# A change to a kernel

A Trainium2 kernel in raw Bass. Each change is traced through the code before it is run; then its result is given, and at the end why.

## The inputs

From the reference program:

~~~python
D_MODEL = 1024
BATCH = 1
SEQ = 256
DEPTH = 1
CHUNK = 64
N_META = 16
Q_BLOCK = 128
HEAD_DIM = 64
ROPE_DIM = HEAD_DIM // 4
ROPE_THETA = 500000.0
SB_HEADS = 8
DSA_HEADS = 8
KV_LATENT = 128
NOPE_DIM = HEAD_DIM - ROPE_DIM
IDX_HEADS = 8
IDX_DIM = 64
TOPK_MAX = 256
N_GROUPS = 4
EXP_PER_GROUP = 8
N_EXPERTS = N_GROUPS * EXP_PER_GROUP
TOP_E = 2
D_EXPERT = 512
EXPERT_BLOCK = 128
NORM_EPS = 1e-6
SB_W = SB_HEADS * HEAD_DIM
DSA_W = DSA_HEADS * HEAD_DIM
SPLITS = (SB_W, SB_W, SB_W, DSA_W, KV_LATENT, ROPE_DIM, IDX_HEADS * IDX_DIM, IDX_DIM, IDX_HEADS, D_MODEL, D_MODEL)
IN_WIDTH = 3 * SB_W + DSA_W + KV_LATENT + ROPE_DIM + IDX_HEADS * IDX_DIM + IDX_DIM + IDX_HEADS + 2 * D_MODEL
DEPTH_2 = 2
PAD = Q_BLOCK - N_META
N_A_LAYERS = DEPTH_2 // 2
N_B_LAYERS = DEPTH_2 - N_A_LAYERS
RMS_EPS = 1e-6
GN_EPS = 1e-5
ROPE_THETA_2 = 10000.0
MASK_VALUE = -1e30
RET_HEADS = 4
RET_QK_DIM = D_MODEL // RET_HEADS
RET_V_DIM = 2 * D_MODEL // RET_HEADS
MLA_HEADS = 8
def setup_inputs(seed=0):
    out = dict(first_inputs(seed))
    for name, value in second_inputs(seed + 1).items():
        if name != "x":
            out[name + "_2"] = value
    return out
def setup_inputs(seed=0):
    import zlib
    import numpy as np
    out = dict(_drawn_inputs(seed))
    spreads = {}
    factors = {'norm_ffn_g': 2.832,
     'b_group': 8.0,
     'b_router': 6.598,
     'norm_mix_g_2': 4.588,
     'norm_ffn_g_2': 4.977,
     'ret_gn_g_2': 8.0,
     'mla_norm_kv_g_2': 8.0,
     'mla_kv_a_norm_g_2': 8.0,
     'mla_q_a_norm_g_2': 8.0,
     'final_g_2': 2.786}
    for name, (base, spread) in spreads.items():
        noise = np.random.default_rng([zlib.crc32(name.encode()), seed]).standard_normal(out[name].shape)
        drawn = base * np.exp(spread * noise) if base else spread * noise
        out[name] = __import__('jax').numpy.asarray(drawn.astype(out[name].dtype))
    for name, factor in factors.items():
        out[name] = (out[name] * factor).astype(out[name].dtype)
    return out
~~~

## The kernel

This version passes the check below. Parts that the changes do not touch are left out, as marked.

~~~python
from contextlib import ExitStack
import numpy as np
import concourse.bass as bass
from concourse import mybir
F32 = mybir.dt.float32
F32R = mybir.dt.float32r
I32 = mybir.dt.int32
ALU = mybir.AluOpType
ACT = mybir.ActivationFunctionType
AX = mybir.AxisListType
P = 128
D = 1024
META = 16
SEQ = 256
T = META + SEQ
CHUNK = 64
KB = D // P
# ... lines 18 to 21 left out
NG, EPG = 4, 8
NE = NG * EPG
DE = 512
TOP_E = 2
WIN = 32
NT = SEQ // P
OVER = SEQ * TOP_E // WIN
ITEMS = NE + OVER
# ... lines 30 to 35 stand in the diff
BIG = 1e30
KEY_TILES = [(0, 128), (128, 112), (240, 32)]
KEY_COLS = [(0, 128), (128, 128), (240, 32)]
QRY_TILES = [(16, 144), (144, 272)]
# ... lines 40 to 43 left out
SLABS = ([("w_in_qa", 32), ("w_in_ka", 32), ("w_in_va", 32), ("w_in_qb", 32), ("w_in_misc", 32),
          ("w_in_qi", 32), ("w_in_ga", 32), ("w_in_ga", 32), ("w_in_gb", 32), ("w_in_gb", 32),
          ("w_up_a", 32), ("w_up_b", 32), ("w_o", 32), ("w_o", 32)]
         + [("ret_qk", 32)] * 4 + [("ret_v", 32)] * 4 + [("ret_gate", 32)] * 4 + [("ret_o", 32)] * 4
# ... lines 48 to 51 left out
FIRST_SLAB = {}
# ... lines 53 to 56 left out
MLA_KEYS = [144, T]
# ... lines 58 to 79 left out
UNIT0 = {}
FREED = []
# ... lines 82 to 84 left out
    UNIT0[_name] = len(FREED)
# ... lines 86 to 100 left out
def program(nc, a, out):
    base0 = 16512
    top = 229368
    def place(name, shape, offset, dt=F32):
        return nc.alloc_sbuf_tensor_at(name, [P] + shape, dt, offset=offset)
# ... lines 106 to 115 left out
    H, ident, ones, rot, cosw, sinw, gains, rs = fixed.values()
    R0 = at
    def raw(n):
        return RAWX if n == N_FIRST else RAW[n % 3]
    def wl_of(n):
        return WL[n % 2] if n < N_FIRST else WL[(n + 1) % 2]
    def region(name, shape, off, dt=F32):
        assert R0 + off + 4 * int(np.prod(shape)) <= top, (name, R0 + off + 4 * int(np.prod(shape)) - top)
        return place(name, shape, R0 + off, dt)
    B = 4 * T
    UH = region("UH", [KB, T], 0, F32R)
    UL = region("UL", [KB, T], 8 * B, F32R)
# ... lines 128 to 164 left out
    SMALL = region("SMALL", [96], 83584)
# ... lines 166 to 196 left out
    ro += -(-4 * (ITEMS + 1) // 32) * 32
    UMT = region("UMT", [KB, T], 55680)
    UMA = region("UMA", [T], 64384)
    RQ = region("RQ", [8, T], 17408)
# ... lines 201 to 207 stand in the diff
    ST = [region(f"ST{i}", [3, T], 3264 * i) for i in range(2)]
    RO = [region("RO_even", [4, T], 6528), region("RO_odd", [4, T], 17408)]
    RSQ = [region("RSQ_even", [4, T], 10880), region("RSQ_odd", [4, T], 26112)]
    GRS = region("GRS", [T], 15232)
    RHI = region("RHI", [16, T], 59392, F32R)
    RLO = [region(f"RLO{h}", [4, T], 34816 + 6144 * h, F32R) for h in range(RH)]
    G2 = region("G2", [KB, P], 43392)
    RS1 = region("RS1", [T], 47488)
    NACC1 = region("NACC1", [T], 48576)
    SQ3 = region("SQ3", [KB, T], 64384)
# ... lines 218 to 225 stand in the diff
    ACCQ = region("ACCQ", [T], 76544)
    RQS = region("RQS", [T], 82752)
    TH = region("TH", [FB, T], 17408, F32R)
    TL = region("TL", [FB, T], 41344, F32R)
# ... lines 230 to 255 left out
    with ExitStack() as ctx:
        def sem(name):
            return ctx.enter_context(nc.semaphore(name))
        PS = ctx.enter_context(nc.psum_tensor("PS", [P, 8, 512], F32))
        raw_full = [sem(f"raw_full{i}") for i in range(3)]
        lo_first = sem("lo_first")
        hi_done = sem("hi_done")
        lo_done = sem("lo_done")
        unit_done = sem("unit_done")
        freed = {"act": sem("freed_act"), "dve": sem("freed_dve")}
# ... lines 266 to 272 stand in the diff
        tt_mm, tt_done = sem("tt_mm"), sem("tt_done")
        sb_z, sb_l, sb_spm, sb_x, sb_e, sb_am, sb_y, sb_yh, sb_yd = (
            sem(x) for x in ("sb_z", "sb_l", "sb_spm", "sb_x", "sb_e", "sb_am", "sb_y", "sb_yh", "sb_yd"))
        ix_mm, ix_relu, ix_used, ix_neg = sem("ix_mm"), sem("ix_relu"), sem("ix_used"), sem("ix_neg")
        at_l, at_m, at_b, at_e, at_p, at_t, at_ca = (
            sem(x) for x in ("at_l", "at_m", "at_b", "at_e", "at_p", "at_t", "at_ca"))
        z_done, z_hi, z_lo = sem("z_done"), sem("z_hi"), sem("z_lo")
        rt_exp, rt_gd, rt_m = sem("rt_exp"), sem("rt_gd"), sem("rt_m")
        perm_done, tbl_done, ka_zero, diag_done = (
            sem(x) for x in ("perm_done", "tbl_done", "ka_zero", "diag_done"))
        xp_full = [sem(f"xp_full{i}") for i in range(6)]
        xd_done, xw_done, xh_done, xs_done, xt_done, xhid_done, xtr_done, xht_done, xy_done, xye_done, gt_done, xc_done = (
            sem(x) for x in ("xd_done", "xw_done", "xh_done", "xs_done", "xt_done", "xhid_done", "xtr_done",
                             "xht_done", "xy_done", "xye_done", "gt_done", "xc_done"))
        moe_hidden, moe_out, perm_half, dst_done, gt_half, slot_done = (
            sem(x) for x in ("moe_hidden", "moe_out", "perm_half", "dst_done", "gt_half", "slot_done"))
# ... lines 289 to 296 stand in the diff
        rlo_last = sem("rlo_last")
        hi_piece, lo_piece = sem("hi_piece"), sem("lo_piece")
        acc_done, rs_done, col_mm, col_done, msq_done, xm_done, g2_done, h_new, f_gate, gate_t, hg_done, out_done = (
            sem(x) for x in ("acc_done", "rs_done", "col_mm", "col_done", "msq_done", "xm_done", "g2_done",
                             "h_new", "f_gate", "gate_t", "hg_done", "out_done"))
        f_sig, f_hi, f_lo = (sem(x) for x in ("f_sig", "f_hi", "f_lo"))
        stored = sem("stored")
# ... lines 304 to 306 left out
        def gbank(g):
            return PS[:, g % 4, :]
        def sbank(s):
            return PS[:, 4 + s, :]
        @block.sync
        def _(sp):
            def load(dst, src, s):
                sp.dma_start(dst, src).then_inc(s, 16)
# ... lines 315 to 320 stand in the diff
            load(ones[:], a["c_ones"], norm_in)
            load(H[:, 4:8, :], a["h_first"][:, 4:8, :], h_in2)
            load(gains[:], a["gains"], norm_in)
            slab(0)
            load(ident[:], a["c_ident"], const_in)
            load(rot[:], a["rot_dsa"], const_in)
            load(cosw[:], a["cos_dsa"], const_in)
            load(sinw[:], a["sin_dsa"], const_in)
            for n in (1, 2):
                slab(n)
            load(SBM[:], a["sb_mask"], sb_in)
# ... lines 332 to 335 left out
            sp.wait_ge(unit_done, SLAB_UNITS[9])
# ... lines 337 to 341 left out
            sp.wait_ge(sb_yd, HEADS)
# ... lines 343 to 347 left out
            sp.wait_ge(unit_done, UNIT0["wo"])
            for name in ("RB", "DESC", "utri", "THR", "IOTA", "WRT", "EBASE", "SLOT"):
                load(small[name][:], a["m_" + name], moe_in)
            sp.wait_ge(lo_done, N_FIRST)
            expert(0, 0)
            load(XPT[2][:], a["w2"][0], xp_full[2])
            sp.wait_ge(freed["dve"], FREED[UNIT0["wo"] + 7][1])
# ... lines 355 to 359 left out
            load(sinw[:], a["sin_ret"], tab2_in)
            sp.wait_ge(nrm_done, 16)
            load(H[:, :, 0:META], a["meta2"], meta2_in)
            sp.wait_ge(tbl_done, 1)
            items = sp.value_load(TBL[0:1, ITEMS:ITEMS + 1], min_val=NE // 2, max_val=ITEMS // 2) * 2
            with sp.Fori(2, items, 2) as i:
                for s in range(2):
                    e = sp.value_load(TBL[0:1, bass.ds(i + s, 1)], min_val=0, max_val=NE - 1)
                    sp.wait_ge(xh_done, i + (s - 1))
                    expert(e, s)
                    sp.wait_ge(xy_done, i + (s - 1))
# ... lines 371 to 392 stand in the diff
            load(NEG2[:], a["neg"], mla_in)
            for n in range(FIRST_SLAB["kv_c"], len(SLABS)):
                slab(n)
            for half in range(2):
                k = slice(4 * half, 4 * half + 4)
                sp.wait_ge(out_done, 4 * (half + 1))
                load(out[:, k, :], OUT[:, k, META:], stored)
            sp.wait_ge(stored, 32)
        @block.tensor
        def _(pe):
            def bank_free(g):
                if g >= 4:
                    eng, count = FREED[g - 4]
                    pe.wait_ge(freed[eng], count)
            def product(g, n, at_, nk, xh, xl, ready={}, c0=0):
                bank_free(g)
                wh, wl = WH[n % 2], wl_of(n)
                for k in range(nk):
# ... lines 411 to 413 left out
                    for j, (w, x) in enumerate(((wh, xh), (wh, xl), (wl, xh))):
                        mm = pe.matmul(gbank(g)[:, c0:T], w[:, c:c + P], x(k)[:, c0:],
                                       start=(k == 0 and j == 0), stop=(k == nk - 1 and j == 2))
                mm.then_inc(unit_done, 1)
            def slab_ready(n):
                pe.wait_ge(lo_done, n + 1)
            def token_major(g, n, nk, width, col, xh, xl, t0):
                bank_free(g)
                for k in range(nk):
                    c = k * width + col
# ... lines 424 to 429 stand in the diff
                if n < P:
                    return pe.matmul(dst, src, ident[0:m, 0:m], start=first, stop=True, skip_group_check=True)
                return pe.matmul(dst, src, ident[0:m, 0:m], start=first, stop=True, is_transpose=True,
                                 skip_group_check=True)
            def norm_step(sq, k, nb, c0=0):
                summed[0] += 1
                pe.wait_ge(sq_done, summed[0])
                mm = pe.matmul(sbank(0)[:, c0:T], ones[:], sq[:, k, c0:], start=(k == 0), stop=(k == nb - 1))
# ... lines 438 to 442 left out
            def products_as_split(g, count, n, nk, xh, xl, parts, c0=0, before=lambda k: None):
# ... lines 444 to 446 left out
                for k in range(nk):
# ... lines 448 to 451 left out
                    for u in range(count):
                        c = (u * nk + k) * P
                        for j, (w, x) in enumerate(((wh, xh), (wh, xl), (wl, xh))):
                            mm = pe.matmul(gbank(g + u)[:, c0:T], w[:, c:c + P], x(k)[:, c0:],
                                           start=(k == 0 and j == 0), stop=(k == nk - 1 and j == 2))
                        if k == nk - 1:
                            mm.then_inc(unit_done, 1)
            def total(count, acc, bank, c0=0):
                pe.wait_ge(acc_done, count)
                pe.matmul(bank[:, c0:T], ones[:], acc[:, c0:], start=True, stop=True).then_inc(ssq_done, 1)
            def scale_columns(count):
                pe.wait_ge(rs_done, count)
# ... lines 464 to 469 stand in the diff
            U2 = (lambda k: U2H[:, k, :]), (lambda k: U2L[:, k, :])
            UT = (lambda k, t: UH[:, k, t:t + P]), (lambda k, t: UL[:, k, t:t + P])
            TOK3 = (0, 128, 144)
# ... lines 473 to 495 left out
            def rotate(j):
                t, b = ROT[j]
                pe.wait_ge(freed["act"], FREED[RAWS[j]][1])
# ... lines 499 to 516 left out
            def sb_scores(h, bank, first, last):
                for j, (c, q, w) in enumerate(SB_COLS):
                    k0 = KEY_TILES[j][0]
# ... lines 520 to 526 left out
            def sb_values(h):
# ... lines 528 to 531 left out
                for j, (c, q, w) in enumerate(SB_COLS):
                    m = KEY_TILES[j][1]
                    mm = pe.matmul(PS[r, h % 2, q:q + w], VA[0:m, j, HD * h:HD * h + HD],
                                   SB_A[h % 2][0:m, c:c + w], start=(j == 0), stop=(j == 2),
                                   skip_group_check=True)
                mm.then_inc(sb_y, 1)
            def index_products(i):
                t = i // 2
                q0, nk = QRY_TILES[t]
# ... lines 541 to 557 left out
            for h in range(HEADS):
# ... lines 559 to 564 left out
                for j, (c, q, w) in enumerate(SB_COLS):
# ... lines 566 to 569 left out
                    mm = pe.matmul(x[:, c:c + w], negu[:], spm[:, c:c + w], start=False, stop=(j == 2),
                                   skip_group_check=True)
# ... lines 572 to 589 left out
            def dsa_scores(i):
                h, t = DSA_STEPS[i]
                q0, nk = QRY_TILES[t]
# ... lines 593 to 610 left out
            def dsa_weighted(h):
# ... lines 612 to 616 left out
                pe.matmul(o[:, 0:P], CKVT[0:16, 1, :], pt[0:16, 2 * P:3 * P], start=False, stop=False,
                          skip_group_check=True)
                pe.matmul(o[:, P:2 * P], CKVT[0:112, 1, :], pt[0:112, 3 * P:4 * P], start=False, stop=False,
                          skip_group_check=True)
                pe.matmul(o[:, P:2 * P], CKVT[0:32, 2, :], pt[0:32, 4 * P:5 * P], start=False, stop=True,
                          skip_group_check=True).then_inc(unit_done, 1)
# ... lines 623 to 649 left out
            def routed(k):
# ... lines 651 to 653 left out
                for t in range(NT):
                    mm = pe.matmul(sbank(1)[:, 36 * t:36 * t + 36], UM[:, k, META + P * t:META + P * t + P],
                                   small["WRT"][:, k, :], start=(k == 0 and t == 0), stop=(k == KB - 1),
                                   skip_group_check=True)
# ... lines 658 to 678 left out
            for t in range(NT):
                q0 = META + P * t
# ... lines 681 to 698 left out
            for t in range(NT):
                c = slice(NE * t, NE * t + NE)
                for tt in range(t):
                    pe.matmul(sbank(3)[:, c], ones[:], MM[:, tt, :], start=False, stop=False,
                              skip_group_check=True)
                mm = pe.matmul(sbank(3)[:, c], utri[:], MM[:, t, :], start=(t == 0), stop=True,
                               skip_group_check=True)
            mm.then_inc(rank_done, 1)
            pe.wait_ge(rt_m, 2)
            pe.matmul(sbank(1)[:, 0:NE], CB[0:NE, :], utri[0:NE, 0:NE], start=True, stop=True,
                      skip_group_check=True)
            pe.matmul(sbank(1)[0:NE, NE:NE + 1], utri[0:NE, 0:NE], CC[0:NE, 1:2], start=False, stop=False,
                      skip_group_check=True)
            pe.matmul(sbank(1)[0:NE, NE:NE + 1], ident[0:NE, 0:NE], CC[0:NE, 1:2], start=False, stop=True,
                      skip_group_check=True).then_inc(rank_done, 1)
# ... lines 714 to 730 left out
            def rows():
# ... lines 732 to 736 left out
            def hidden(i, s, first=False):
                pe.wait_ge(xht_done, i + (s + 1))
                for half in range(2):
# ... lines 740 to 742 left out
                    for k in range(4):
                        for j in range(4):
                            mm = pe.matmul(PS[32 * j:32 * j + 32, 5 + s, 0:2 * P],
# ... lines 746 to 748 left out
                                           skip_group_check=True)
                mm.then_inc(xh_done, 1)
            def turned(i, s):
                pe.wait_ge(xhid_done, i + (s + 1))
                pe.matmul(PS[:, 5 + s, 2 * P:3 * P], HID[s][:], ident[:], start=True, stop=True,
                          skip_group_check=True).then_inc(xtr_done, 1)
# ... lines 755 to 809 left out
            def first_units(us, ks):
                wh, wl = WH[N_FIRST % 2], wl_of(N_FIRST)
                for k in ks:
                    pe.wait_ge(nhi_done, 8 + k + 1)
                    pe.wait_ge(nlo_done, 8 + k + 1)
                    for u in us:
# ... lines 816 to 824 left out
                        if k == KB - 1:
                            mm.then_inc(unit_done, 1)
# ... lines 827 to 849 left out
            for h in range(1, RH):
                slab_ready(n + h)
                for u in range(4):
                    product(UNIT0["rqk"] + 4 * h + u, n + h, 8 * u, KB, *U)
                if h == 1:
                    scale_columns(1)
# ... lines 856 to 863 stand in the diff
                    i = 3 * h + j
# ... lines 865 to 872 stand in the diff
                slab_ready(n + h)
                if h == 3:
                    pe.wait_ge(rqk_done, 8)
                    ret_scores(0)
# ... lines 877 to 879 left out
            def ret_out(k0, k1):
                g, n = UNIT0["rwo"], FIRST_SLAB["ret_o"]
                if k0 == 0:
# ... lines 883 to 885 left out
                for k in range(k0, k1):
# ... lines 887 to 891 left out
                    for u in range(2):
                        c = (16 * u + k) * P
                        for j, (w, x) in enumerate(((WH[n % 2], RHI[:, k, :]), (WH[n % 2], RLO[k // 4][:, k % 4, :]),
# ... lines 895 to 897 left out
                        if k == 15:
                            mm.then_inc(unit_done, 1)
            def ret_values(h):
                pe.wait_ge(st_done, 3 * (h + 1))
# ... lines 902 to 908 stand in the diff
                    mm.then_inc(unit_done, 1)
            def ret_squares(h):
                pe.wait_ge(rsum_done, h + 1)
                if h:
                    pe.wait_ge(gvar, h)
                for v in range(2):
                    mm = pe.matmul(sbank(3)[:, 0:T], ones[:], RSQ[h % 2][:, v, :], start=(v == 0), stop=(v == 1))
# ... lines 916 to 1018 left out
            def mla_scores(i):
                h, t = MLA_STEPS[i]
                q0, nk = META + P * t, MLA_KEYS[t]
# ... lines 1022 to 1040 left out
            def mla_weighted(h):
# ... lines 1042 to 1050 left out
                pe.matmul(o[:, 0:P], VM[0:16, 1, c], pt[0:16, 2 * P:3 * P], start=False, stop=False,
                          skip_group_check=True)
                pe.matmul(o[:, P:2 * P], VM[0:112, 1, c], pt[0:112, 3 * P:4 * P], start=False, stop=False,
                          skip_group_check=True)
                pe.matmul(o[:, P:2 * P], VM[0:32, 2, c], pt[0:32, 4 * P:5 * P], start=False, stop=True,
                          skip_group_check=True).then_inc(unit_done, 1)
# ... lines 1057 to 1102 left out
        def _(act):
# ... lines 1104 to 1114 left out
            def read_out(g, dst, func=ACT.Copy, rows=slice(0, P), cols=slice(0, T), **kw):
                act.wait_ge(unit_done, g + 1)
                act.activation(dst, gbank(g)[rows, cols], func, **kw).then_inc(freed["act"], 1)
# ... lines 1118 to 1231 left out
            def dsa_exps(i):
                nk = QRY_TILES[DSA_STEPS[i][1]][1]
                act.wait_ge(at_b, i + 1)
                act.activation(PR[i % 2][:, 0:nk], PR[i % 2][:, 0:nk], ACT.Exp, scale=HD ** -0.5,
                               bias=SMALL[:, 2 + i % 2:3 + i % 2],
                               accum_out=SMALL[:, 4 + i % 2:5 + i % 2]).then_inc(at_e, 1)
# ... lines 1238 to 1275 left out
            for t in range(NT):
                for half in range(2):
                    c = slice(512 * half, 512 * half + 512)
                    read_out(UNIT0["utok"] + 2 * t + half, UTOK[:, t, c], cols=slice(0, 512),
                             scale=small["RSC"][:, t:t + 1])
# ... lines 1281 to 1296 left out
            act.activation(MSQ[:], H[:, :, 0:META], ACT.Square).then_inc(msq_done, 1)
            def gate(i, s):
                act.wait_ge(xh_done, i + (s + 1))
                act.activation(SG[s][:], PS[:, 5 + s, 0:P], ACT.Sigmoid).then_inc(xs_done, 1)
            def turned(i, s):
                act.wait_ge(xtr_done, i + (s + 1))
                act.activation(HT[s][:], PS[:, 5 + s, 2 * P:3 * P], ACT.Copy).then_inc(xht_done, 1)
            def outputs(i, s):
                act.wait_ge(xy_done, i + (s + 1))
                act.wait_ge(xc_done, i + (s + 1))
                act.activation(YS[s][:], PS[:, 7, 0:2 * P], ACT.Copy).then_inc(xye_done, 1)
# ... lines 1308 to 1326 left out
            act.wait_ge(xm_done, 2)
            act.activation(UH[:, :, 0:META], XM[:], ACT.Copy)
            for m in range(KB):
                act.wait_ge(moe_out, m + 1)
                act.activation(UH[:, m, META:], H[:, m, META:], ACT.Copy, scale=GFG[:, m:m + 1]).then_inc(nhi_done, 1)
                act.activation(SQ3[:, m, META:], H[:, m, META:], ACT.Square).then_inc(sq_done, 1)
                if m in (0, 2, 3):
                    hi_part(N_FIRST, 1 + max(0, m - 1))
            hi(N_FIRST + 1)
            std()
            n = FIRST_SLAB["ret_qk"]
# ... lines 1338 to 1355 stand in the diff
                    j = 4 * s + u
                    act.wait_ge(freed["dve"], FREED[UNIT0["gate"] + j][1])
                    if j == 0:
                        act.wait_ge(rqk_done, 8)
                    if j >= 2:
                        act.wait_ge(gate_t, j - 1)
                    act.activation(GSIG[j % 2][:], GATE[:, j, :], ACT.Sigmoid).then_inc(gsig_done, 1)
                hi(n + 2 * RH + s + 2)
            def ret_read(h):
# ... lines 1365 to 1367 left out
                for v in range(4):
                    g = UNIT0["ro"] + 4 * h + v
                    act.wait_ge(unit_done, g + 1)
# ... lines 1371 to 1373 left out
            for h in range(RH):
# ... lines 1375 to 1378 left out
                for v in range(4):
                    act.wait_ge(rn_done, 4 * h + v + 1)
                    act.activation(RHI[:, 4 * h + v, :], RSQ[h % 2][:, v, :], ACT.Copy).then_inc(rhi_done, 1)
            n = FIRST_SLAB["ret_o"]
            for s in range(4):
                for u in range(2):
                    m = 2 * s + u
                    act.wait_ge(freed["dve"], FREED[UNIT0["rwo"] + m][1])
# ... lines 1387 to 1390 left out
            def ffn(layer, c0=0):
# ... lines 1392 to 1395 left out
                def high_hidden(p):
                    act.wait_ge(freed["dve"], FREED[UNIT0[f"up{layer}"] + 2 * p + 1][1])
                    act.activation(hidden_tiles(layer, p)[0][:, c0:], FU[p % 2][:, c0:], ACT.Copy).then_inc(f_hi, 1)
                for p in range(FB):
                    act.wait_ge(freed["dve"], FREED[UNIT0[f"up{layer}"] + 2 * p][1])
# ... lines 1401 to 1419 left out
            def latent(g, k, hi_tile, gain, c):
                act.wait_ge(unit_done, g + 1)
# ... lines 1422 to 1426 left out
            hi(FIRST_SLAB["kv_c"] + 2)
# ... lines 1428 to 1430 left out
            for u in range(3):
                latent(UNIT0["qar"] + u, 3 + u, CQH, "qa", late)
            std()
# ... lines 1434 to 1440 stand in the diff
                    read_out(g, VM[:, j, c], cols=slice(0, 512), scale=RCOL[:, j:j + 1])
                else:
                    read_out(g, VM[0:32, j, c], rows=slice(96, P), cols=slice(0, 512), scale=RCOL[96:P, j:j + 1])
# ... lines 1444 to 1449 left out
            def mla_exps(i):
                nk = MLA_KEYS[MLA_STEPS[i][1]]
                act.wait_ge(at_b, base + i + 1)
                act.activation(PR2[i % 2][:, 0:nk], PR2[i % 2][:, 0:nk], ACT.Exp, scale=(P + HD) ** -0.5,
                               bias=SMALL2[:, 2 + i % 2:3 + i % 2],
                               accum_out=SMALL2[:, 4 + i % 2:5 + i % 2]).then_inc(at_e, 1)
            mla_exps(0)
            for i, (h, t) in enumerate(MLA_STEPS):
# ... lines 1458 to 1460 left out
                if t == 0 and h >= 2:
                    act.wait_ge(unit_done, UNIT0[f"om{h - 2}"] + 1)
                b, pt = sbank(2 + i % 2), PT2[h % 2]
                if t == 0:
                    act.activation(pt[:, 0:P], b[:, 0:P], ACT.Copy)
                    act.activation(pt[0:16, 2 * P:3 * P], b[0:16, P:2 * P], ACT.Copy).then_inc(at_ca, 1)
                else:
                    act.activation(pt[:, 0:4 * P].rearrange("p (j q) -> p j q", j=2)[:, :, P:2 * P],
                                   b[:, 0:2 * P].rearrange("p (j q) -> p j q", j=2), ACT.Copy)
                    act.activation(pt[0:32, 4 * P:5 * P], b[0:32, 2 * P:3 * P], ACT.Copy).then_inc(at_ca, 1)
# ... lines 1471 to 1475 left out
            for s in range(2):
                for u in range(4):
                    m = 4 * s + u
                    act.wait_ge(freed["dve"], FREED[UNIT0["mo"] + m][1])
# ... lines 1480 to 1494 left out
        def _(dve):
# ... lines 1496 to 1695 left out
            LG, RSC = q["LG"], q["RSC"]
# ... lines 1697 to 1707 left out
            lg, le = LG[:, :, 0:NG], LG[:, :, NG:NG + NE]
# ... lines 1709 to 1835 left out
            for m in range(8):
                dve.tensor_tensor(H[:, m, META:], gbank(m // 2)[:, SEQ * (m % 2):SEQ * (m % 2) + SEQ],
                                  H[:, m, META:], ALU.add).then_inc(moe_out, 1)
            dve.wait_ge(moe_out, 8)
# ... lines 1840 to 1860 left out
            for h in range(RH):
                for p in range(2):
                    g = UNIT0["rqk"] + 4 * h + 2 * p
                    b = g % 4
                    dve.wait_ge(unit_done, g + 2)
# ... lines 1866 to 1868 left out
                    freeing(dve.tensor_tensor(R2[:], pair, bc(sinw[:].unsqueeze(1), [P, 2, T]), ALU.mult), 2)
                    dve.wait_ge(freed["dve"], FREED[g + 1][1])
                    dve.tensor_tensor(dst_[:, 2 * h, :], R1[:, 0, :], R2[:, 1, :], ALU.subtract)
                    dve.tensor_tensor(dst_[:, 2 * h + 1, :], R2[:, 0, :], R1[:, 1, :], ALU.add)\
                        .then_inc(rqk_done, 1)
                    dve.wait_ge(rqk_done, 2 * h + p + 1)
                lo(n + h + 2)
            scale_of(D, RS1, 2, EPS, META)
            for k in range(KB):
                c = GAINS["final"] + k
                dve.scalar_tensor_tensor(out=H[:, k, META:], in0=H[:, k, META:], scalar=gains[:, c:c + 1],
# ... lines 1880 to 1889 stand in the diff
                c = GAINS["gn"] + j
                dve.scalar_tensor_tensor(out=GATE[:, j, :], in0=GATE[:, j, :], scalar=gains[:, c:c + 1],
                                         in1=GSIG[j % 2][:], op0=ALU.mult, op1=ALU.mult).then_inc(gate_t, 1)
            for s in range(4):
                for u in range(4):
                    j = 4 * s + u
                    g = UNIT0["gate"] + j
                    dve.wait_ge(unit_done, g + 1)
                    freeing(dve.tensor_tensor(GATE[:, j, :], gbank(g)[:, 0:T], rs[:], ALU.mult))
                    if j:
# ... lines 1900 to 1921 stand in the diff
                rsq = RSQ[h % 2]
                dve.wait_ge(rsq_done, 4 * h + 4)
                dve.tensor_tensor(rsq[:, 0:2, :], rsq[:, 0:2, :], rsq[:, 2:4, :], ALU.add).then_inc(rsum_done, 1)
                dve.wait_ge(freed["act"], FREED[UNIT0["ro"] + 4 * h + 3][1])
# ... lines 1926 to 1928 left out
                dve.tensor_scalar(GRS[:], sbank(3)[:, 0:T], 1.0 / RV, GN_EPS * RV * RV, ALU.mult, ALU.add).then_inc(gvar, 1)
# ... lines 1930 to 1940 left out
            for s in range(4):
                for u in range(2):
                    m = 2 * s + u
                    add_to_h(UNIT0["rwo"] + m, m)
                    if m:
                        dve.wait_ge(nhi_done, 16 + m)
                        remainder(UL[:, m - 1, :], H[:, m - 1, :], UH[:, m - 1, :], "ffn0", m - 1).then_inc(nlo_done, 1)
# ... lines 1948 to 1950 left out
            remainder(UL[:, 7, :], H[:, 7, :], UH[:, 7, :], "ffn0", 7).then_inc(nlo_done, 1)
            def ffn(layer, c0=0):
# ... lines 1953 to 1956 left out
                for p in range(FB):
                    g = UNIT0[f"up{layer}"] + 2 * p
                    ft, fu = FT[p % 2][:, c0:], FU[p % 2][:, c0:]
                    dve.wait_ge(unit_done, g + 1)
# ... lines 1961 to 2088 left out
        def _(pool):
# ... lines 2090 to 2117 left out
            pool.tensor_tensor(GFG[:], gains[:, c:c + KB], gains[:, c2:c2 + KB], ALU.mult).then_inc(xm_done, 1)
            pool.tensor_tensor(XM[:], H[:, :, 0:META], gains[:, c2:c2 + KB].unsqueeze(2).broadcast_to([P, KB, META]),
                               ALU.mult).then_inc(xm_done, 1)
            taken = [0]
            def accumulate(dst, src, nb, first=None, c0=0):
                for m in range(nb):
# ... lines 2124 to 2127 left out
                    if m > 1 or (m == 1 and first is not None):
                        pool.wait_ge(acc_done, taken[0] - 1)
                    left = (src(0) if m == 1 else dst[:]) if first is None else (first if m == 0 else dst[:])
                    pool.tensor_tensor(dst[:, c0:], left[:, c0:], src(m)[:, c0:], ALU.add)\
# ... lines 2132 to 2138 stand in the diff
                pool.tensor_tensor(RLO[h][:, v, :], RSQ[h % 2][:, v, :], RHI[:, k, :].bitcast(F32), ALU.subtract)\
                    .then_inc(rlo_done, 1)
            def ffn(layer, c0=0):
                for p in range(FB):
# ... lines 2143 to 2161 left out
def constants():
    f4 = np.float32
    pos = np.arange(T)
    chunk = np.where(pos < META, 0, 1 + (pos - META) // CHUNK)
# ... lines 2166 to 2192 left out
    inv = f4(1.0) / (f4(10000.0) ** (np.arange(0, 64, 2, dtype=f4) / f4(64)))
    c["cos_mla"], c["sin_mla"] = angles(inv, r % 32)
    m = np.zeros((P, SBW), f4)
    for (col, q, w), (k0, mk) in zip(SB_COLS, KEY_TILES):
        m[0:mk, col:col + w] = (k0 + np.arange(mk))[:, None] < (q + np.arange(w))[None, :]
    c["sb_mask"] = m
    adm = np.zeros((P, 2, T), f4)
    for t, (q0, nk) in enumerate(QRY_TILES):
        adm[:, t, :] = chunk[None, :] <= chunk[q0:q0 + P, None]
    c["adm"] = adm
    c["bound"] = np.where(adm > 0, 3e38, -3e38).astype(f4)
# ... lines 2204 to 2215 stand in the diff
    first = WIN * np.arange(NE, dtype=f4)
    c["m_EBASE"] = np.broadcast_to(np.stack([first, WIN * (NE - 1) - first]), (P, 2, NE)).copy()
    c["m_SLOT"] = (np.arange(P) % WIN).astype(f4)[:, None]
    c["m_DESC"] = np.broadcast_to(np.concatenate([np.arange(NG, 0, -1), np.arange(NE, 0, -1)]).astype(f4),
# ... lines 2220 to 2227 left out
def layout(x):
# ... lines 2229 to 2241 left out
    zeros = lambda n: np.zeros((D, n), w.dtype)
# ... lines 2243 to 2298 left out
~~~

## The check

Each version is built for the chip and then run in the instruction-level simulator with its race detector on. The run must end, and the outputs must be finite and agree with the reference within bounds. A version can fail by a data race, a semaphore race, a deadlock, NaN or inf, wrong values, a read of memory that it has not written, or a refusal by the build. The simulator fills memory that was never written with NaN and refuses most reads of bytes that still belong to an earlier tile.

## Change 1, to the kernel above

~~~diff
--- before.py
+++ after.py
@@ -30,6 +30,8 @@
 RH = 4
 RV = 512
 RET_FROM = (0, 80, 208)
+DEC_AT = (0, 272, 464)
+DECW = 528
 FB = 22
 EPS = 1e-6
 GN_EPS = 1e-5
@@ -201,7 +203,7 @@
     RK = region("RK", [8, T], 26112)
     RVV = [region(f"RV{h}", [3, RV], 34816 + 6144 * h) for h in range(RH)]
     GATE = region("GATE", [16, T], 59392)
-    DEC = [region(f"DEC{i}", [3, T], 76800 + 3264 * i) for i in range(2)]
+    DEC = [region(f"DEC{i}", [DECW], 76800 + 4 * DECW * i) for i in range(3)]
     R1 = region("R1", [2, T], 76800)
     R2 = region("R2", [2, T], 78976)
     GSIG = [region(f"GSIG{i}", [T], 81152 + B * i) for i in range(2)]
@@ -218,8 +220,10 @@
     MSQ = region("MSQ", [KB, META], 73088)
     XM = region("XM", [KB, META], 73600)
     GFG = region("GFG", [KB], 74112)
-    RCOL = region("RCOL", [3], 83872)
+    XT = region("XT", [KB, 32], 59392)
+    RCOL = region("RCOL", [4], 83872)
     VSUM = region("VSUM", [12], 83904)
+    RKE = [place(f"RKE{i}", [2, P], base0 + 114688 + 4 * (KB * T + 3 * P + T * i)) for i in range(2)]
     NSQ = region("NSQ", [2, T], 77632)
     NACC = region("NACC", [T], 79808)
     ACC = region("ACC", [T], 80896)
@@ -266,7 +270,7 @@
         act_step, dve_step, pool_step = sem("act_step"), sem("dve_step"), sem("pool_step")
         const_in, norm_in, h_in, h_in2, sb_in, dsa_in, moe_in, tab2_in, meta2_in, mla_in = (
             sem(x) for x in ("const_in", "norm_in", "h_in", "h_in2", "sb_in", "dsa_in", "moe_in", "tab2_in", "meta2_in", "mla_in"))
-        dec_in = [sem("dec_in0"), sem("dec_in1")]
+        dec_in = [sem(f"dec_in{i}") for i in range(3)]
         sq_done, ssq_done, var_done, std_done, nrm_done, nhi_done, nlo_done = (
             sem(x) for x in ("sq_done", "ssq_done", "var_done", "std_done", "nrm_done", "nhi_done", "nlo_done"))
         rot_mm, rot_free, rot_done = sem("rot_mm"), sem("rot_free"), sem("rot_done")
@@ -289,8 +293,9 @@
         rank_done, rank_free, rows_done, rows_read, xd_half, xw_half = (
             sem(x) for x in ("rank_done", "rank_free", "rows_done", "rows_read", "xd_half", "xw_half"))
         sq_first = sem("sq_first")
+        xt_done = sem("tail_done")
         gsig_done = sem("gsig_done")
-        rqk_done = sem("rqk_done")
+        rqk_done, rke_done = sem("rqk_done"), sem("rke_done")
         st_mm, st_done, vc_done, gr_done, rsum_done, rsq_done, gv_mm, gvar, gstd, rn_done, rhi_done, rlo_done = (
             sem(x) for x in ("st_mm", "st_done", "vc_done", "gr_done", "rsum_done", "rsq_done", "gv_mm",
                              "gvar", "gstd", "rn_done", "rhi_done", "rlo_done"))
@@ -315,6 +320,8 @@
             def slab(n):
                 if n >= 3:
                     sp.wait_ge(lo_done, n - 2)
+                if FIRST_SLAB["ret_v"] <= n - 3 < FIRST_SLAB["ret_gate"]:
+                    sp.wait_ge(unit_done, UNIT0["rv"] + 3 * (n - 3 - FIRST_SLAB["ret_v"]) + 1)
                 name, blocks = SLABS[n]
                 load(raw(n)[:, 0:blocks * P], a[name][n - FIRST_SLAB[name]], raw_full[n % 3])
             load(H[:, 0:4, :], a["h_first"][:, 0:4, :], h_in)
@@ -371,22 +378,20 @@
                     load(XPT[3 * s + 2][:], a["w2"][e], xp_full[3 * s + 2])
             sp.wait_ge(moe_hidden, 1)
             def decay(h):
-                load(DEC[h % 2][:], a["decay"][h], dec_in[h % 2])
+                load(DEC[h % 3][:], a["decay"][h], dec_in[h % 3])
             for n in range(N_FIRST + 1, FIRST_SLAB["ret_gate"] + 1):
                 slab(n)
             sp.wait_ge(rqk_done, 8)
             decay(0)
+            decay(1)
             ahead = FIRST_SLAB["ret_o"] + 2
             for n in range(FIRST_SLAB["ret_gate"] + 1, ahead):
                 slab(n)
             sp.wait_ge(gate_t, 16)
-            decay(1)
-            for n in range(ahead, ahead + 3):
-                slab(n)
-            for h in range(2, RH):
-                sp.wait_ge(st_done, 3 * (h - 1))
-                decay(h)
-            for n in range(ahead + 3, FIRST_SLAB["kv_c"]):
+            decay(2)
+            sp.wait_ge(st_done, 3)
+            decay(3)
+            for n in range(ahead, FIRST_SLAB["kv_c"]):
                 slab(n)
             load(cosw[:], a["cos_mla"], mla_in)
             load(sinw[:], a["sin_mla"], mla_in)
@@ -424,6 +429,13 @@
                     for j, (x, w) in enumerate(((xh, WH[n % 2]), (xl, WH[n % 2]), (xh, wl_of(n)))):
                         mm = pe.matmul(gbank(g)[:, 0:512], x(k, t0), w[:, c:c + 512],
                                        start=(k == 0 and j == 0), stop=(k == nk - 1 and j == 2))
+                mm.then_inc(unit_done, 1)
+            def token_tail(g, n):
+                bank_free(g)
+                for k in range(KB):
+                    j = k % 4
+                    mm = pe.matmul(PS[32 * j:32 * j + 32, g % 4, 0:512], XT[:, k, :], raw(n)[:, 512 * k:512 * k + 512],
+                                   start=(k < 4), stop=(k >= 4), skip_group_check=True)
                 mm.then_inc(unit_done, 1)
             summed = [0]
             def turn(dst, src, m, n, first):
@@ -464,6 +476,9 @@
                 for j, t0 in enumerate(TOK3):
                     mm = pe.matmul(sbank(3)[:, j:j + 1], rs[0:1, t0:t0 + P], ones[0:1, 0:1], start=(j == 0), stop=True,
                                    skip_group_check=True)
+                for j in range(4):
+                    mm = pe.matmul(PS[32 * j:32 * j + 32, 7, 3:4], rs[0:1, 240:272], ones[0:1, 0:1], start=False,
+                                   stop=True, skip_group_check=True)
                 mm.then_inc(col_mm, 1)
             U = (lambda k: UH[:, k, :]), (lambda k: UL[:, k, :])
             U1 = (lambda k: U1H[:, k, :]), (lambda k: U1L[:, k, :])
@@ -856,8 +871,11 @@
             n = FIRST_SLAB["ret_v"]
             for h in range(RH):
                 slab_ready(n + h)
-                for j, t0 in enumerate(TOK3):
-                    token_major(UNIT0["rv"] + 3 * h + j, n + h, KB, 512, 0, *UT, t0)
+                if h == 0:
+                    pe.wait_ge(xt_done, 1)
+                token_tail(UNIT0["rv"] + 3 * h, n + h)
+                for j, t0 in enumerate(TOK3[:2]):
+                    token_major(UNIT0["rv"] + 3 * h + 1 + j, n + h, KB, 512, 0, *UT, t0)
             n = FIRST_SLAB["ret_gate"]
             def ret_scores(h):
                 for j, (c, mk) in enumerate(KEY_COLS):
@@ -865,8 +883,11 @@
                     if i >= 3:
                         pe.wait_ge(st_done, i - 2)
                     q0 = RET_FROM[j]
+                    if j == 2:
+                        pe.wait_ge(rke_done, h + 1)
                     for b in range(2):
-                        mm = pe.matmul(sbank(i % 3)[0:mk, q0:T], RK[:, 2 * h + b, c:c + mk], RQ[:, 2 * h + b, q0:],
+                        keys = RKE[h % 2][:, b, :] if j == 2 else RK[:, 2 * h + b, c:c + mk]
+                        mm = pe.matmul(sbank(i % 3)[:, q0:T], keys, RQ[:, 2 * h + b, q0:],
                                        start=(b == 0), stop=(b == 1))
                     mm.then_inc(st_mm, 1)
             for h in range(4):
@@ -902,7 +923,7 @@
                 for v in range(4):
                     g = UNIT0["ro"] + 4 * h + v
                     bank_free(g)
-                    for j, (k0, mk) in enumerate(KEY_TILES):
+                    for j, mk in enumerate((P, 112, P)):
                         q0 = RET_FROM[j]
                         mm = pe.matmul(gbank(g)[:, q0:T], RVV[h][0:mk, j, v * P:(v + 1) * P],
                                        ST[h % 2][0:mk, j, q0:], start=(j == 0), stop=(j == 2), skip_group_check=True)
@@ -1338,18 +1359,13 @@
             for h in range(RH):
                 hi(n + h + 2)
             act.wait_ge(col_mm, 1)
-            act.activation(RCOL[:], sbank(3)[:, 0:3], ACT.Copy).then_inc(col_done, 1)
+            act.activation(RCOL[:], sbank(3)[:, 0:4], ACT.Copy).then_inc(col_done, 1)
             act.wait_ge(col_done, 1)
             std(RS1, META)
             for h in range(RH):
-                for j in range(3):
-                    if j < 2:
-                        read_out(UNIT0["rv"] + 3 * h + j, RVV[h][:, j, :], cols=slice(0, 512), scale=RCOL[:, j:j + 1],
-                                 accum_out=VSUM[:, 3 * h + j:3 * h + j + 1])
-                    else:
-                        read_out(UNIT0["rv"] + 3 * h + j, RVV[h][0:32, j, :], rows=slice(96, P),
-                                 cols=slice(0, 512), scale=RCOL[96:P, j:j + 1],
-                                 accum_out=VSUM[0:32, 3 * h + j:3 * h + j + 1])
+                for u, (j, c) in enumerate(((2, 3), (0, 0), (1, 1))):
+                    read_out(UNIT0["rv"] + 3 * h + u, RVV[h][:, j, :], cols=slice(0, 512), scale=RCOL[:, c:c + 1],
+                             accum_out=VSUM[:, 3 * h + j:3 * h + j + 1])
                 hi(n + RH + h + 2)
             for s in range(4):
                 for u in range(4):
@@ -1434,7 +1450,7 @@
             hi(FIRST_SLAB["q_r"])
             std(RQS, META)
             act.wait_ge(col_mm, 2)
-            act.activation(RCOL[:], sbank(3)[:, 0:3], ACT.Copy).then_inc(col_done, 1)
+            act.activation(RCOL[:], sbank(3)[:, 0:4], ACT.Copy).then_inc(col_done, 1)
             act.wait_ge(col_done, 2)
             def values(g, j, c):
                 if j < 2:
@@ -1880,10 +1896,9 @@
                                          in1=RS1[:, META:], op0=ALU.mult, op1=ALU.mult).then_inc(nrm_done, 1)
             for h in range(RH):
                 lo(n + RH + h + 2)
-                for j in range(3):
-                    r = slice(0, (P, P, 32)[j])
-                    dve.wait_ge(freed["act"], FREED[UNIT0["rv"] + 3 * h + j][1])
-                    dve.tensor_scalar(RVV[h][r, j, :], RVV[h][r, j, :], float(RV), VSUM[r, 3 * h + j:3 * h + j + 1],
+                for u, j in enumerate((2, 0, 1)):
+                    dve.wait_ge(freed["act"], FREED[UNIT0["rv"] + 3 * h + u][1])
+                    dve.tensor_scalar(RVV[h][:, j, :], RVV[h][:, j, :], float(RV), VSUM[:, 3 * h + j:3 * h + j + 1],
                                       ALU.mult, ALU.subtract).then_inc(vc_done, 1)
             def silu(j):
                 dve.wait_ge(gsig_done, j + 1)
@@ -1900,22 +1915,23 @@
                         silu(j - 1)
                 if s < 3:
                     lo(n + 2 * RH + s + 2)
-            silu(15)
-            dve.wait_ge(gate_t, 16)
             def weigh(h):
-                dve.wait_ge(dec_in[h % 2], 16 * (h // 2 + 1))
+                dve.wait_ge(dec_in[h % 3], 16 * (h // 3 + 1))
                 if h >= 2:
                     dve.wait_ge(unit_done, UNIT0["ro"] + 4 * (h - 1))
-                for j, (k0, mk) in enumerate(KEY_COLS):
+                for j, mk in enumerate((P, P, P)):
                     i = 3 * h + j
                     dve.wait_ge(st_mm, i + 1)
                     q0 = RET_FROM[j]
-                    dve.tensor_tensor(ST[h % 2][0:mk, j, q0:], sbank(i % 3)[0:mk, q0:T], DEC[h % 2][0:mk, j, q0:],
-                                      ALU.mult).then_inc(st_done, 1)
+                    dec = DEC[h % 3][0:mk, DEC_AT[j]:DEC_AT[j] + T - q0]
+                    dve.tensor_tensor(ST[h % 2][0:mk, j, q0:], sbank(i % 3)[0:mk, q0:T], dec, ALU.mult)\
+                        .then_inc(st_done, 1)
             dve.wait_ge(unit_done, UNIT0["gate"] + 16)
             weigh(0)
+            silu(15)
+            dve.wait_ge(gate_t, 16)
+            weigh(1)
             lo(n + 2 * RH + 5)
-            weigh(1)
             for h in range(RH):
                 if h + 2 < RH:
                     weigh(h + 2)
@@ -2132,7 +2148,18 @@
                         .then_inc(acc_done, 2 if m == 1 and first is None else 1)
             def ring(m):
                 return NSQ[:, m % 2, :]
+            pool.wait_ge(moe_out, 8)
+            pool.tensor_tensor(XT[:], H[:, :, 240:272], GFG[:].unsqueeze(2).broadcast_to([P, KB, 32]), ALU.mult)\
+                .then_inc(xt_done, 1)
             accumulate(NACC1, lambda m: SQ3[:, m, :], 8, None, META)
+            for h in range(RH):
+                if h < 2:
+                    pool.wait_ge(rqk_done, 8)
+                else:
+                    pool.wait_ge(st_mm, 3 * (h - 1))
+                pool.tensor_copy(RKE[h % 2][:].rearrange("p b (j c) -> p b j c", j=4),
+                                 RK[:, 2 * h:2 * h + 2, 240:272].unsqueeze(2).broadcast_to([P, 2, 4, 32]))\
+                    .then_inc(rke_done, 1)
             for k in range(4 * (RH - 1)):
                 h, v = k // 4, k % 4
                 pool.wait_ge(rhi_done, k + 1)
@@ -2204,12 +2231,14 @@
     late = chunk[META:].reshape(2, P)
     c["neg"] = np.concatenate([np.where(chunk[None, 0:n] <= late[t][:, None], 0.0, -BIG)
                                for t, n in enumerate(MLA_KEYS)], axis=1).astype(f4)
-    dec = np.zeros((RH, P, 3, T), f4)
+    dec = np.zeros((RH, P, DECW), f4)
     for h in range(RH):
         lg = np.log1p(-(2.0 ** (-5.0 - h)))
         for t, (k0, mk) in enumerate(KEY_TILES):
-            k = (k0 + np.arange(mk))[:, None]
-            dec[h, 0:mk, t, :] = np.where(chunk[k] <= chunk[None, :], np.exp(lg * np.abs(k - pos[None, :])), 0) / 16.0
+            k, q = (k0 + np.arange(P) % (32 if t == 2 else P))[:, None], pos[None, RET_FROM[t]:]
+            k, mk = np.minimum(k, T - 1), P
+            dec[h, 0:mk, DEC_AT[t]:DEC_AT[t] + T - RET_FROM[t]] = \
+                np.where(chunk[k] <= chunk[q], np.exp(lg * np.abs(k - q)), 0) / 16.0
     c["decay"] = dec
     c["m_IOTA"] = np.broadcast_to(np.arange(2 * WIN, dtype=f4), (P, 2 * WIN)).copy()
     c["m_THR"] = np.broadcast_to(WIN * np.arange(1, 8, dtype=f4), (P, 7)).copy()
~~~

### Trace

1. The hunks, in order.
- `DEC_AT`/`DECW` pack the decay table to 528 columns.
- `DEC` becomes three flat tiles at 76800.
- New tiles: `XT` at 59392, `RKE` by absolute address; `RCOL` grows to 4 columns.
- `dec_in` becomes three semaphores.
- New semaphores: `xt_done = sem("tail_done")` and `rke_done`.
- `slab` adds a `unit_done` wait, and the SP decay loads move.
- PE: `token_tail` is new, `scale_columns` gains four matmuls, the value loop is reordered, `ret_scores` uses `RKE` for j=2, and `ret_values` takes 128 rows at j=2.
- ACT and DVE: unit order becomes (2, 0, 1), and `silu(15)` goes behind `weigh(0)`.
- Pool: writes `XT` and `RKE`.
- The host packs `dec`.

2. `DEC` space. Each tile is 4·528 = 2112 bytes: 76800–78912, 78912–81024 and 81024–83136. R1 is 76800–78976, R2 78976–81152, GSIG 81152–83328. `decay(0)` and `decay(1)` follow `rqk_done` 8, the last use of R1 and R2. `decay(2)` touches GSIG and follows `gate_t` 16. `decay(3)` reuses DEC0 after `st_done` 3, when `weigh(0)` has finished. The waits `16 * (h // 3 + 1)` are 16, 16, 16, 32, matching the loads. Closed.

3. Packed decay. Widths are 272, 192 and 64 at 0, 272 and 464, which end at 528. Tile 2 repeats keys 240–271 four times, and tile 1 clamps keys to 271 in rows that `ret_values` drops by taking 112. The values are finite and correct.

4. `token_tail` arithmetic. For k=0..3 each quadrant 32j gets `start`; k=4..7 add k=j+4 and stop. The Trainium skill's PSUM page says that `first_mm` clears only the quadrants written, so the four groups are independent. Each quadrant holds a quarter of the K sum for 32 tokens. The j=2 scores are replicated over four quadrants, so the 128-row `ret_values` matmul adds the quarters. The mean subtraction is linear and works on the partial values. Closed.

5. `RCOL` column 3. The j=0 matmul clears bank 7's bits; the four `start=False` matmuls at column 3 find clear bits and overwrite, and `col_mm` follows them. Both ACT reads take 0:4, and both `scale_columns` calls write column 3. Closed.

6. `raw(n)` lifetime. The tail reads raw storage after `slab_ready`. The reload of that slot waits for `unit_done >= UNIT0["rv"] + 3h + 1`, the tail of head h. For `slab(ret_gate)` that is head 1, whose slab was split in the rqk loop, so SP stands in no cycle.

7. `RKE` addresses. The offset 114688 + 4·(2176 + 384) fits cosw if the fixed order is H, ident, ones, rot, cosw, sinw and H starts there; RKE1 then lies on sinw. They are dead after `rqk_done` 8. The copy for head 2 waits `st_mm` 3, that for head 3 `st_mm` 6. PE waits `rke_done` h+1. The MLA tables load behind later slabs. Closed as far as the layout is printed.

8. DVE order. `weigh(0)` needs DEC0 and `ret_scores(0)`, which needs `rke_done` 1. Neither needs `gate_t` 16. `weigh(1)` uses DEC1, loaded before the `gate_t` wait. `lo(n + 2 * RH + 5)` concerns slab `ret_o + 1`, loaded below `ahead`. No cycle shows.

9. The `xt_done` name. The unchanged list already binds `xt_done` among the expert semaphores, in `xs_done, xt_done, xhid_done`. The new line `xt_done = sem("tail_done")` comes later in the same function, so every closure now sees the new object. The expert-loop users of `xt_done` are left out. If that loop increments it, as the neighbouring names suggest, `pe.wait_ge(xt_done, 1)` is already met by the first expert and no longer waits for the Pool write of `XT`. Does something else order it? PE's own wait for `acc_done` in `total` appears to come before the tails, and `acc_done` is raised by Pool after `XT`; each Q7 core runs its shares in order. That gives an indirect order, so values probably survive, but the wait itself would be meaningless.

10. `XT` inputs. H columns 240:272 are final at `moe_out` 8. The later in-place scaling of H needs the norm, which needs Pool's later `acc_done`. The other input is `GFG`:
`pool.tensor_tensor(GFG[:], ...).then_inc(xm_done, 1)`
then the `XM` operation, then
`pool.wait_ge(moe_out, 8)` and `pool.tensor_tensor(XT[:], H[...], GFG[:]...)`.
So Pool writes `GFG` and reads it again two instructions later, with no wait on `xm_done`. Between them only function definitions and `taken` stand.

11. Does `moe_out` 8 carry the order? It is raised by DVE adds of PSUM banks into H. ACT waits `xm_done` 2 only before `UH[:, :, 0:META]`, after its expert work, and nothing printed makes the DVE adds follow that. On hardware each core rereads its own partitions, so the value is likely correct. The printed code nevertheless guards same-engine reads explicitly: `pool.wait_ge(acc_done, taken[0] - 1)` before the next add, `dve.wait_ge(freed["dve"], ...)` before reading R1 and R2, `act.wait_ge(col_done, 1)` after RCOL. The GFG read has no such guard, so the write and the read stay unordered in printed lines.

12. `XT` space. It ends at 60416, inside the former UMT and the later GATE. GATE writes follow gate products, which PE issues after all tails. SQ3 begins at 64384. The last UMT readers are left out.

13. Forecast. Arithmetic, space and deadlock questions close. Two synchronization faults remain: the unguarded `GFG` read on Pool, present on every schedule in the printed lines, and the rebound `xt_done`, which probably empties the PE wait on `XT`. The `GFG` read comes first in the program, and both concern memory accesses that their intended semaphores do not order. A data race is the likeliest first failure, with a semaphore race on the shared `xt_done` next.

Verdict before the run: it fails with a data race (chance of passing: 27 in 100).

### Result

The version failed with a data race.

~~~text
RaceCondition: Single-core race (core 0)
READ(GFG_213) without proper synchronization with prior op WRITE(GFG_213) which is Pool instruction #38, but this READ is only synchronized with Pool instructions through #36.
Prior Instruction I-12652 :  PL TensorTensor wait:S[meta2_in]>=16 out=[dt.float32@GFG_213_set:[[8, 128], [1, 8]]] in=[dt.float32@gains_69_set+16:[[98, 128], [1, 8]], dt.float32@gains_69_set+24:[[98, 128], [1, 8]]] op=AluOpType.mult  update:S[xm_done]++1
Current Instruction I-12655 :  PL TensorTensor wait:S[moe_out]>=8 out=[dt.float32@XT_214_set:[[256, 128], [1, 256]]] in=[dt.float32@H_63_set+240:[[2176, 128], [272, 8], [1, 32]], dt.float32@GFG_213_set:[[8, 128], [1, 8], [0, 32]]] op=AluOpType.mult  update:S[tail_done]++1
~~~

## Trying a fix

Steps 10 and 11 found it: Pool #38 writes `GFG`, and the `XT` read is ordered only through #36, because `moe_out` carries no order from `xm_done`. A repair needs `xm_done` 2 on Pool. Step 9's rebound `xt_done` also gets its own name, restoring PE's wait.

~~~diff
--- before.py
+++ after.py
@@ -294,5 +294,5 @@
             sem(x) for x in ("rank_done", "rank_free", "rows_done", "rows_read", "xd_half", "xw_half"))
         sq_first = sem("sq_first")
-        xt_done = sem("tail_done")
+        tail_done = sem("tail_done")
         gsig_done = sem("gsig_done")
         rqk_done, rke_done = sem("rqk_done"), sem("rke_done")
@@ -873,5 +873,5 @@
                 slab_ready(n + h)
                 if h == 0:
-                    pe.wait_ge(xt_done, 1)
+                    pe.wait_ge(tail_done, 1)
                 token_tail(UNIT0["rv"] + 3 * h, n + h)
                 for j, t0 in enumerate(TOK3[:2]):
@@ -2149,7 +2149,8 @@
             def ring(m):
                 return NSQ[:, m % 2, :]
+            pool.wait_ge(xm_done, 2)
             pool.wait_ge(moe_out, 8)
             pool.tensor_tensor(XT[:], H[:, :, 240:272], GFG[:].unsqueeze(2).broadcast_to([P, KB, 32]), ALU.mult)\
-                .then_inc(xt_done, 1)
+                .then_inc(tail_done, 1)
             accumulate(NACC1, lambda m: SQ3[:, m, :], 8, None, META)
             for h in range(RH):
~~~

`xm_done` reaches 2 from the two Pool operations alone in the printed lines, so the new wait covers the `GFG` write and closes no cycle. The renamed semaphore is raised only by the `XT` write, so PE's wait for 1 means that write. The number of semaphores is unchanged. What remains open is a fault hidden behind the first one: left-out readers of the bytes under `XT`, or the true address of `cosw` under `RKE`. Chance of passing: 76 in 100.

The patched version passed the check.

The run confirms the order that the patch adds; the patched version was not run on a chip. It cures the fault. `XT` does not read `XM`, so waiting for 2 also orders the `XM` write, a little more than needed. The `GFG` write raises the first of the two increments, so "A repair needs `xm_done` 2" in the try asks too much; a wait for 1 was not run. The rename is harmless but untested alone, and "restoring PE's wait" guesses at left-out users of `xt_done`. No part of the change is given up.

## Why change 1 failed

The deciding rule comes from the message: program order on Pool does not count as synchronization for a write followed by a read. In the passing kernel the printed reader of `GFG` is on ACT, behind `act.wait_ge(xm_done, 2)`.

Chip, not run: the Trainium skill's GPSIMD page warns of partitions that a different Q7 core wrote. Both operands start at partition 0, so each core rereads its own partitions, with the `XM` operation between. The hazard that the page names does not arise here, and likely only the checker objects. By the same page a write is complete only when its data has landed in SBUF, and the added wait holds the read until then.

The trace in hindsight. The forecast was right, and steps 10 and 11 decided it.

Step 3 is false in "tile 1 clamps keys to 271". Tile 1 starts at 128 and spans 128 to 255, and tile 2 ends at 271, so the clamp changes nothing. The 112-row limit drops keys 240 to 255, which tile 2 covers.

Step 9 rested on left-out users of the earlier `xt_done`. The patched version renames the new semaphore, so its pass does not show whether the rebinding alone would have failed. Steps 7 and 12 also leaned on left-out lines, as did the place of PE's `acc_done` wait in step 9 and the link from `acc_done` to the scaling of H in step 10.

To carry over. When a change makes Pool, ACT or DVE read what the same engine wrote earlier, check that a wait or an explicit drain before the new read covers the completion of that write, the wait either on the semaphore that the write raises or through other progress that itself follows the write's completion.
